# A change to a kernel

A Trainium2 kernel in raw Bass for eight cores. Each change is traced through the code before it is run; then its result is given, and at the end why.

## The inputs

From the reference program:

~~~python
D_MODEL = 1024
BATCH = 8
SEQ = 2048
DEPTH = 1
GRID_W = 64
MEM_LEN = 256
NA_HEADS = 8
NA_HEAD_DIM = 64
NA_WIDTH = NA_HEADS * NA_HEAD_DIM
NA_KH_MAX = 8
NA_KW = 16
NA_QB = 16
NA_KB = 32
HG_HEADS = 4
HG_KDIM = 128
HG_VDIM = 128
HG_QK = HG_HEADS * HG_KDIM
HG_V = HG_HEADS * HG_VDIM
HG_CHUNK = 64
MEM_HEADS = 4
MEM_HEAD_DIM = 128
MEM_WIDTH = MEM_HEADS * MEM_HEAD_DIM
N_BRANCH = 3
D_FF = 4 * D_MODEL
ALPHA = (2.0 * DEPTH) ** 0.25
BETA = (8.0 * DEPTH) ** -0.25
LN_EPS = 1e-5
RMS_EPS = 1e-6
_IN_SIZES = (NA_WIDTH, NA_WIDTH, NA_WIDTH, HG_QK, HG_V, HG_V, HG_QK, HG_QK, MEM_WIDTH, N_BRANCH * D_MODEL)
_IN_COL_SCALE = (1.0, 1.0, BETA, 1.0, BETA, 1.0, 1.0, 1.0, 1.0, 1.0)
IN_COLS = sum(_IN_SIZES)
def setup_inputs(seed: int = 0) -> dict:
    key = jax.random.key(seed)
    ks = jax.random.split(key, 20)
    f32 = jnp.float32
    nrm = lambda k, shape, s: jax.random.normal(k, shape, f32) * s
    col_scale = jnp.asarray(np.concatenate([np.full(n, s, np.float32) for n, s in zip(_IN_SIZES, _IN_COL_SCALE)]))
    mem_kv_scale = jnp.concatenate([jnp.ones((MEM_WIDTH,), f32), jnp.full((MEM_WIDTH,), BETA, f32)])
    return {
        "x": nrm(ks[0], (BATCH, SEQ, D_MODEL), 1.0),
        "mem": nrm(ks[1], (BATCH, MEM_LEN, D_MODEL), 1.0),
        "ln_emb_g": 1.0 + nrm(ks[2], (D_MODEL,), 0.02),
        "ln_emb_b": nrm(ks[3], (D_MODEL,), 0.02),
        "w_in": nrm(ks[4], (DEPTH, D_MODEL, IN_COLS), D_MODEL ** -0.5) * col_scale,
        "na_rpb": nrm(ks[5], (DEPTH, NA_HEADS, 2 * NA_KH_MAX - 1, 2 * NA_KW - 1), 0.02),
        "hg_lb_logits": nrm(ks[6], (2, DEPTH + 1, HG_QK), 0.5),
        "hg_norm_g": 1.0 + nrm(ks[7], (DEPTH, HG_V), 0.02),
        "w_mem_kv": nrm(ks[8], (DEPTH, D_MODEL, 2 * MEM_WIDTH), D_MODEL ** -0.5) * mem_kv_scale,
        "w_branch_na": nrm(ks[9], (DEPTH, NA_WIDTH, D_MODEL), BETA * NA_WIDTH ** -0.5),
        "w_branch_hg": nrm(ks[10], (DEPTH, HG_V, D_MODEL), BETA * HG_V ** -0.5),
        "w_branch_mem": nrm(ks[11], (DEPTH, MEM_WIDTH, D_MODEL), BETA * MEM_WIDTH ** -0.5),
        "w_out": nrm(ks[12], (DEPTH, D_MODEL, D_MODEL), BETA * D_MODEL ** -0.5),
        "ln1_g": 1.0 + nrm(ks[13], (DEPTH, D_MODEL), 0.02),
        "ln1_b": nrm(ks[14], (DEPTH, D_MODEL), 0.02),
        "w_ff1": nrm(ks[15], (DEPTH, D_MODEL, D_FF), BETA * D_MODEL ** -0.5),
        "w_ff2": nrm(ks[16], (DEPTH, D_FF, D_MODEL), BETA * D_FF ** -0.5),
        "ln2_g": 1.0 + nrm(ks[17], (DEPTH, D_MODEL), 0.02),
        "ln2_b": nrm(ks[18], (DEPTH, D_MODEL), 0.02),
    }
~~~

## The kernel

This version passes the check below. Parts that the changes do not touch are left out, as marked.

~~~python
import numpy as np
from contextlib import ExitStack
import concourse.bass as bass
import concourse.mybir as mybir
from concourse.bass_utils import run_bass_kernel_spmd
F32 = mybir.dt.float32
BF16 = mybir.dt.bfloat16
AF = mybir.ActivationFunctionType
ALU = mybir.AluOpType
T = 2048
D = 1024
NT = 16
# ... lines 13 to 16 left out
class Arena:
    def __init__(self, big, cap_bytes):
        self.big = big
        self.cap = cap_bytes
    def at(self, off, shape, dt):
        n = 1
        for s in shape[1:]:
            n *= s
        esz = 4 if dt == F32 else 2
        assert off % 4 == 0
        assert off + n * esz <= self.cap, (off, shape, self.cap)
        ap = self.big[:, off // 2: off // 2 + n * esz // 2]
        if dt == F32:
            ap = ap.bitcast(F32)
        if len(shape) == 3:
            ap = ap.rearrange("p (a b) -> p a b", a=shape[1])
        elif len(shape) == 4:
            ap = ap.rearrange("p (a b c) -> p a b c", a=shape[1], b=shape[2])
        if shape[0] != 128:
            ap = ap[0:shape[0]]
        return ap
# ... lines 38 to 42 left out
        self.top = lo
    def alloc(self, shape, dt):
        n = 1
        for s in shape[1:]:
            n *= s
        nbytes = n * (4 if dt == F32 else 2)
        nbytes = (nbytes + 63) // 64 * 64
        off = self.top
        assert off + nbytes <= self.hi, ("arena overflow", off, nbytes, self.hi)
        self.top += nbytes
        return self.a.at(off, shape, dt)
# ... lines 54 to 61 left out
def _na_mask_tile(j, c):
    rs = lambda r: int(np.clip(r - 4, 0, 24))
    m = np.full((128, 128), NEG, np.float32)
    kc = np.arange(64)[:, None]
    qc = np.arange(64)[None, :]
    c0 = np.clip(qc - 8, 0, 48)
# ... lines 68 to 78 left out
    kc = np.arange(64)[:, None]
# ... lines 80 to 116 left out
CAP = 211968
KB = 1024
class Eng:
# ... lines 120 to 123 left out
    def wait_ge(self, sem, value):
        if value <= 0 or self.passed.get(sem.name, 0) >= value:
            return
        if self.held is not None:
            self.e.wait_ge(self.held[0], self.held[1])
        self.held = (sem, value)
        self.passed[sem.name] = value
    def go(self, ins, sem=None):
        if self.held is not None:
            ins._wait_ge(self.held[0], self.held[1])
            self.held = None
        if sem is not None:
            ins.then_inc(sem, 1)
    def dma(self, out, in_, sem):
        if self.held is not None:
            self.e.wait_ge(self.held[0], self.held[1])
            self.held = None
        self.e.dma_start(out=out, in_=in_).then_inc(sem, 16)
def build_program():
    nc = bass.Bass("TRN2", target_bir_lowering=False)
    def din(name, shape):
        return nc.dram_tensor(name, list(shape), F32, kind="ExternalInput").ap()
    x_d = din("x", [T, D])
    mem_d = din("mem", [256, D])
    lnp_d = din("lnp", [6, D])
# ... lines 149 to 156 stand in the diff
    w_ff1_d = din("w_ff1", [D, 4096])
    w_ff2_d = din("w_ff2", [4096, D])
    ident_d = din("ident", [128, 128])
    hgm_d = din("hgm", [2, 128, 128])
    nab_d = din("nab", [8, 128, 896])
    nam_d = din("nam", [128, 2688])
    lbl_d = din("lbl", [128, 16])
    hgn_d = din("hgn", [128, 4])
    lnpT_d = din("lnpT", [128, 48])
    y_d = nc.dram_tensor("y", [T, D], F32, kind="ExternalOutput").ap()
    with ExitStack() as stack:
        big = stack.enter_context(nc.sbuf_tensor("big", [128, CAP // 2], BF16))
        pp = [stack.enter_context(nc.psum_tensor(f"pp{i}", [128, 1024], F32)) for i in range(4)]
        A = Arena(big, CAP)
        pe, act, dve, pool, sp = Eng(nc.tensor), Eng(nc.scalar), Eng(nc.vector), Eng(nc.gpsimd), Eng(nc.sync)
        def bank(k):
            return pp[k // 2][:, (k % 2) * 512:(k % 2) * 512 + 512]
        def sem(name):
            return stack.enter_context(nc.semaphore(name))
        def wsrc(ap):
            return ap.rearrange("(c p) n -> p c n", p=128)
        cb = Bump(A, 0, 12 * KB)
        ident = cb.alloc([128, 128], F32)
# ... lines 180 to 185 left out
        identb = cb.alloc([128, 128], BF16)
# ... lines 187 to 189 left out
        rec_s = [cb.alloc([128, 8], F32) for _ in range(4)]
# ... lines 191 to 195 left out
        RA, RB, RC, RD, TOP = 20 * KB, 52 * KB, 100 * KB, 132 * KB, CAP
        x0T = A.at(RA, [128, 8, T], BF16)
# ... lines 198 to 202 left out
        y_memT = A.at(RB + 32 * KB, [128, 4, T], BF16)
        ph = Bump(A, RC, TOP)
        wbuf = [ph.alloc([128, 8, 640], BF16) for _ in range(2)]
        ph_mark = ph.top
# ... lines 207 to 220 left out
        HGQ, HGF, HGB, HGO = 0, 1, 2, 3
        hp = Bump(A, RC, TOP)
# ... lines 223 to 233 left out
        hx = Bump(A, RB + 32 * KB, RB + 48 * KB)
        Sbf = [hx.alloc([128, 32, 128], BF16) for _ in range(2)]
        hy = Bump(A, 12 * KB, 20 * KB)
        Rr = [hy.alloc([128, 8, 128], F32) for _ in range(2)]
        hz = Bump(A, cb.top, 12 * KB)
        At = [hz.alloc([128, 2, 2, 128], BF16) for _ in range(2)]
        on = hz.alloc([128, 4, 128], F32)
        Xh = hp.alloc([128, 1024], F32)
        eT = [[hp.alloc([128, 32], F32) for _ in range(2)] for _ in range(2)]
# ... lines 243 to 256 stand in the diff
        sg = [p3.alloc([128, 512], F32) for _ in range(2)]
        macc = [p3.alloc([128, 512], F32) for _ in range(2)]
        tmpm = [p3.alloc([128, 512], F32) for _ in range(2)]
        wmg, wmb = [None, None], [None, None]
        for k in (1, 0):
            wmg[k] = p3.alloc([128, 8, 384], BF16)
            wmb[k] = p3.alloc([128, 4, 384], BF16)
        x1 = [A.at((179 + 4 * i if i < 7 else 171 + 4 * (i - 7) if i < 9 else 151 + 4 * (i - 9) if i < 14
                    else 92 + 4 * (i - 14)) * KB, [128, D], F32) for i in range(NT)]
# ... lines 266 to 276 left out
        d_const, d_gb = sem("d_const"), sem("d_gb")
        g_eps, v_lb, a_lb, v_om = sem("g_eps"), sem("v_lb"), sem("a_lb"), sem("v_om")
        d_x0 = [sem(f"d_x0_{i}") for i in range(NX)]
        d_id, v_g0, v_x0 = sem("d_id"), sem("v_g0"), sem("v_x0")
        v_st0, v_ag0, a_sq0, v_rc0, v_nm0 = (sem(n) for n in ("v_st0", "v_ag0", "a_sq0", "v_rc0", "v_nm0"))
        a_ln0, p_tr0, a_x0T = sem("a_ln0"), sem("p_tr0"), sem("a_x0T")
        d_wna = [sem(f"d_wna{i}") for i in range(3)]
        d_mask, d_nab = sem("d_mask"), [sem("d_nab0"), sem("d_nab1")]
        g_ones, p_naw, a_nae, g_bias = sem("g_ones"), sem("p_naw"), sem("a_nae"), sem("g_bias")
        p_sc, v_sc, a_pT, p_av, a_av = (sem(n) for n in ("p_sc", "v_sc", "a_pT", "p_av", "a_av"))
        v_rcn, v_yst, p_yna, a_yna = (sem(n) for n in ("v_rcn", "v_yst", "p_yna", "a_yna"))
        d_whs, d_whv = [sem(f"d_whs{i}") for i in range(4)], sem("d_whv")
        g_scm, p_hgw, a_hge, g_idb = sem("g_scm"), sem("p_hgw"), sem("a_hge"), sem("g_idb")
        a_G, g_K, v_I, a_X, v_kt, a_E, v_qt, g_eT = (sem(n) for n in (
            "a_G", "g_K", "v_I", "a_X", "v_kt", "a_E", "v_qt", "g_eT"))
        g_vz, d_vb, p_T, a_T, p_kv, v_R, g_S = (sem(n) for n in ("g_vz", "d_vb", "p_T", "a_T", "p_kv", "v_R", "g_S"))
# ... lines 293 to 301 stand in the diff
        d_wo, d_g1, p_o3, v_o3 = sem("d_wo"), sem("d_g1"), sem("p_o3"), sem("v_o3")
        v_st1, v_ag1, a_sq1, v_rc1, v_g1 = (sem(n) for n in ("v_st1", "v_ag1", "a_sq1", "v_rc1", "v_g1"))
        v_x1, a_x1b, p_tr1, a_x1T = (sem(n) for n in ("v_x1", "a_x1b", "p_tr1", "a_x1T"))
        d_w1, d_w2, d_g2 = [sem("d_w1_0"), sem("d_w1_1")], [sem(f"d_w2_{i}") for i in range(3)], sem("d_g2")
        p_f, a_rl, v_h, p_y, v_y = (sem(n) for n in ("p_f", "a_rl", "v_h", "p_y", "v_y"))
        v_st2, v_ag2, a_sq2, v_rc2, v_g2 = (sem(n) for n in ("v_st2", "v_ag2", "a_sq2", "v_rc2", "v_g2"))
        v_out, d_y = sem("v_out"), sem("d_y")
# ... lines 309 to 315 left out
        for tb in range(1, 4):
# ... lines 317 to 320 left out
        na_order = [x[1:] for x in start_order if x[0] == "p"]
        def na_group(tb, r):
            return na_order.index((tb, r))
        na_heads = [(hb, h, j) for hb in range(4) for h in (2 * hb, 2 * hb + 1) for j in range(NT)]
        HV0, HV1 = 10, 6
# ... lines 326 to 333 stand in the diff
        hg_tiles = []
        for m in range(8):
            hg_tiles += [7 - m, 8 + m] if m % 2 == 0 else [7 - m, 8 + m]
        def hg_slot(i):
            b = (7 - i) // 2 if i < 8 else (i - 8) // 2
# ... lines 339 to 345 left out
        def Q(ap, qr):
            return ap[:, qr * 512:(qr + 1) * 512]
# ... lines 348 to 383 left out
        def sp_program():
            for i in range(NT):
                sp.wait_ge(v_x0, i - NX + 1)
# ... lines 387 to 395 left out
            sp.dma(namask, nam_d, d_mask)
            for h in range(8):
                sp.wait_ge(g_bias, 5 * (h - 1))
                sp.dma(nabias[h % 2], nab_d[h], d_nab[h % 2])
            for h in range(4):
                sp.wait_ge(p_kv, 16 * h)
                sp.wait_ge(a_hge, 28)
                sp.wait_ge(g_vz, 1)
# ... lines 404 to 417 stand in the diff
                    sp.wait_ge(g_m, 64)
                elif i >= 7:
                    sp.wait_ge(p_br, 84)
                if i == 9:
                    sp.dma(g1, lnp_d[2:3, :].to_broadcast([128, D]), d_g1)
                    sp.dma(b1, lnp_d[3:4, :].to_broadcast([128, D]), d_g1)
                sp.dma(x1[i], x_d[i * 128:(i + 1) * 128, :], d_x1[i])
            sp.wait_ge(v_r3, 16)
            sp.dma(g2, lnp_d[4:5, :].to_broadcast([128, D]), d_g2)
            sp.dma(b2, lnp_d[5:6, :].to_broadcast([128, D]), d_g2)
            for i in range(NT):
                sp.wait_ge(v_out, i + 1)
                sp.dma(y_d[i * 128:(i + 1) * 128, :], x1[i], d_y)
            sp.e.wait_ge(d_y, 16 * NT)
        def pool_program():
# ... lines 433 to 459 left out
            def load_w(kind, h):
                pool.wait_ge(p_hgw, hg_index(kind, h - 1, 3) + 1)
# ... lines 462 to 467 left out
            def hg_eT(h, d):
                pool.wait_ge(a_E, 2 * (2 * h + d) + 2)
                pool.wait_ge(g_S, 16 * (h - 1))
# ... lines 471 to 479 left out
            pool.go(e.memset(vblk, 0.0), g_vz)
            for qr in range(4):
                hg_K(0, 0, qr)
            hg_eT(0, 0)
            for qr in range(4):
# ... lines 485 to 491 stand in the diff
                    load_w(HGF, 1)
                    load_w(HGB, 1)
                    load_w(HGQ, 1)
                for k in range(8):
                    n = 4 if k < 7 else 3
                    for d in range(2):
                        pool.wait_ge(v_R, 62 * h + 2 * (4 * k + n - 1) + d + 1)
                        pool.wait_ge(g_eT, 2 * h + d + 1)
# ... lines 500 to 506 left out
                if h + 1 < 4:
                    load_w(HGO, h + 1)
                    if h + 2 < 4:
                        load_w(HGF, h + 2)
                    hg_eT(h + 1, 0)
# ... lines 512 to 531 stand in the diff
                if 1 <= j and j + 1 < 8:
                    pool.wait_ge(p_br, 12 * j)
                    pool.dma(wmg[(j + 1) % 2], wsrc(w_mg_d[j + 1]), d_wm[(j + 1) % 2])
                    pool.dma(wmb[(j + 1) % 2], wsrc(w_mb_d[j + 1]), d_wm[(j + 1) % 2])
                for tb in range(4):
# ... lines 537 to 562 left out
        def pe_program():
            e = nc.tensor
            def x0_T(i):
                bk = bank(6 + i % 2).bitcast(BF16)
# ... lines 567 to 569 left out
                for kc in range(8):
                    pe.go(e.transpose(out=bk[:, kc * 128:(kc + 1) * 128], in_=xb[i % 4][:, kc * 128:(kc + 1) * 128],
                                      identity=identb), p_tr0 if kc == 7 else None)
            def na_proj(tb, r):
                g = na_group(tb, r)
                bk = bank(g % 6)
# ... lines 576 to 614 left out
            for hb in range(4):
# ... lines 616 to 621 left out
                for j4 in range(4):
                    n = 4 * hb + j4
                    bk = bank(6 + n % 2)
                    pe.wait_ge(v_yst, hb + 1)
                    pe.wait_ge(a_yna, n - 1)
                    for q in range(4):
                        pe.go(e.transpose(out=bk[:, q * 128:(q + 1) * 128], in_=yst[:, j4 * 4 + q, :], identity=ident),
                              p_yna if q == 3 else None)
            pe.wait_ge(a_yna, 16)
            def hg_proj(kind, h, n):
# ... lines 632 to 645 stand in the diff
                    pe.go(m, p_hgw if kc == 7 else None)
            def hg_T(h, b):
                if b == 1 and h >= 1:
                    pe.wait_ge(v_y3, 4 * h)
                elif b >= 1:
                    pe.wait_ge(a_T, 4 * h + b)
                elif h >= 1:
                    pe.wait_ge(v_y3, 4 * h - 1)
                pe.wait_ge(g_idb, 1)
                pe.wait_ge(v_kt, 2 * (2 * h) + 1 + b // 2)
                pe.wait_ge(v_kt, 2 * (2 * h + 1) + 1 + b // 2)
                bk = bank(5).bitcast(BF16)
# ... lines 658 to 663 left out
            def hg_KV(h, n):
                pe.wait_ge(a_T, 4 * h + n // 4 + 1)
                pe.wait_ge(d_vb, 32 * (h + 1))
                if n < 2:
                    pe.wait_ge(v_At, 8 * h)
                else:
                    pe.wait_ge(v_R, 62 * h + 4 * (n - 1))
# ... lines 671 to 675 left out
            def hg_A(h, m):
                if m < 2:
                    pe.wait_ge(v_R, 62 * h + 60 + 2 * m)
                else:
                    pe.wait_ge(v_At, 8 * h + m - 1)
                pe.wait_ge(v_qt, 4 * h + 4)
# ... lines 682 to 688 left out
            def hg_O(h, m):
                for s in range(2):
                    i = hg_tiles[2 * m + s]
                    b, place = hg_slot(i)
                    pe.wait_ge(v_At, 8 * h + m + 1)
                    pe.wait_ge(a_on, 4 * h + b - 1)
                    pe.wait_ge(g_S, 16 * h + max(2 * ((2 * i) // 4) + 1, 2 * ((31 - 2 * i - 1) // 4) + 2))
# ... lines 696 to 708 left out
            def hg_yT(h, b):
                pe.wait_ge(a_on, 4 * h + b + 1)
# ... lines 711 to 714 left out
                else:
                    pe.wait_ge(v_y3, 4 * h + b)
# ... lines 717 to 729 left out
            for h in range(4):
                hg_T(h, 0)
                for n in range(NT):
                    hg_KV(h, n)
                    if n < 4 and h + 1 < 4:
                        hg_proj(HGF, h + 1, n)
                    if n % 4 == 1 and n < 13:
                        if n == 1 and h >= 1:
                            hg_yT(h - 1, 3)
# ... lines 739 to 744 stand in the diff
                        hg_A(h, m + 1)
                    hg_O(h, m)
# ... lines 747 to 818 stand in the diff
                for tb in range(4):
                    for b in range(3):
                        n = 12 * j + 3 * tb + b
                        tsl = slice(tb * 512, (tb + 1) * 512)
                        pe.wait_ge(a_gate, n - 3)
                        for kc in range(8):
                            pe.go(e.matmul(out=bank((2 * n) % 8), lhsT=wmg[j % 2][:, kc, b * 128:(b + 1) * 128],
                                           rhs=x0T[:, kc, tsl], start=(kc == 0), stop=(kc == 7)),
# ... lines 827 to 836 left out
            for x in tail_order:
                b, n = tail_bank[x], tail_cnt[x]
                bk = bank(b)
                if b in last:
                    pe.wait_ge(last[b][0], last[b][1])
                if x[0] == "o":
                    _, i, hf = x
# ... lines 844 to 857 left out
                elif x[0] == "f":
                    _, g, fb, tb = x
# ... lines 860 to 866 left out
                else:
                    _, g, i, hf = x
# ... lines 869 to 877 left out
        def act_program():
            e = nc.scalar
            def copy(out, in_, s, func=AF.Copy, scale=1.0):
                act.go(e.activation(out=out, in_=in_, func=func, scale=scale), s)
            act.wait_ge(g_eps, 2)
            def ln0_sqrt(i):
                act.wait_ge(v_ag0, i + 1)
                act.go(e.activation(out=lnst[:, i, 2:3], in_=lnst[:, i, 1:2], func=AF.Sqrt, bias=epsln[:, 0:1],
                                    scale=1.0), a_sq0)
# ... lines 887 to 890 left out
            def na_evict(tb, r):
                g = na_group(tb, r)
                act.wait_ge(p_naw, g + 1)
                bk = bank(g % 6)
                if r < 8:
                    copy((qT if r < 4 else kT)[:, r % 4, tb * 512:(tb + 1) * 512], bk, a_nae,
                         scale=(0.125 if r < 4 else 1.0))
# ... lines 898 to 909 left out
            for hb in range(4):
                u0 = 32 * hb
                for u in range(u0, u0 + 34):
# ... lines 913 to 917 left out
                    if u >= u0 + 2:
# ... lines 919 to 921 left out
                        copy(ystraw[:, na_heads[k][2], na_heads[k][1] % 2, :], bank(6 + k % 2)[:, 0:66], a_av)
                for j4 in range(4):
                    n = 4 * hb + j4
                    act.wait_ge(p_yna, n + 1)
                    copy(y_naT[:, hb, j4 * 512:(j4 + 1) * 512], bank(6 + n % 2), a_yna)
            def hg_evict(kind, h, n):
                G = hg_index(kind, h, n)
                act.wait_ge(p_hgw, G + 1)
# ... lines 930 to 935 stand in the diff
                elif kind == HGO:
                    act.wait_ge(v_y3, 4 * h)
                    copy(Q(sogT, n), bk, a_hge, func=AF.Silu)
                else:
                    act.wait_ge(v_kt, 2 * (2 * h + (kind == HGB)))
                    copy(Q(sK, n), bk, a_hge, func=AF.Sigmoid)
            def hg_G(h, d, qr):
                col = d * 4 + h
                act.wait_ge(a_hge, hg_index(HGF if d == 0 else HGB, h, qr) + 1)
                act.wait_ge(v_om, 1)
                act.wait_ge(a_lb, 1)
                act.wait_ge(v_qt, 2 * (2 * h + d))
                act.wait_ge(g_eT, 2 * h + d)
                act.go(e.activation(out=Q(GI, qr), in_=Q(sK, qr), func=AF.Ln, bias=lbv[:, col:col + 1],
                                    scale=omv[:, col:col + 1]), a_G)
            def hg_X(h, d, j):
                n = 2 * (2 * h + d) + j
                act.wait_ge(v_I, n + 1)
                act.wait_ge(v_kt, n)
                copy(Xh, H2(GI, half_of(d, j)), a_X, func=AF.Exp, scale=-1.0)
            def hg_E(h, d, j):
                act.wait_ge(v_I, 2 * (2 * h + d) + j + 1)
                copy(H2(GI, half_of(d, j)), H2(GI, half_of(d, j)), a_E, func=AF.Exp)
# ... lines 959 to 962 left out
            def hg_norm(h, b):
                B = 4 * h + b
                bk = bank(6 + b % 2)
                act.wait_ge(p_o, 2 * B + 2)
                for q in range(4):
                    act.go(e.activation(out=junk[:, q, :], in_=bk[:, q * 128:(q + 1) * 128], func=AF.Square,
                                        accum_out=ssq[B % 2][:, q:q + 1]), a_sq if q == 3 else None)
                act.wait_ge(a_sq, B + 1)
                act.go(e.activation(out=rsd[B % 2], in_=ssq[B % 2], func=AF.Ln, bias=epsrms[:, 0:1], scale=1.0 / 128.0),
                       a_rl1)
                act.wait_ge(a_rl1, B + 1)
                act.go(e.activation(out=rsd[B % 2], in_=rsd[B % 2], func=AF.Exp, scale=-0.5), a_rsd)
                act.wait_ge(a_rsd, B + 1)
                act.wait_ge(p_yT, B)
                for q in range(4):
                    act.go(e.activation(out=on[:, q, :], in_=bk[:, q * 128:(q + 1) * 128], func=AF.Copy,
                                        scale=rsd[B % 2][:, q:q + 1]), a_on if q == 3 else None)
# ... lines 980 to 999 left out
            for h in range(4):
                more = h + 1 < 4
                hg_ktok(h, 0)
                for n in range(4):
                    if more:
                        hg_evict(HGF, h + 1, n)
                    if n == 1:
                        hg_ktok(h, 1)
# ... lines 1008 to 1017 stand in the diff
                        hg_E(h + 1, 0, j)
                    for n in range(4):
                        hg_evict(HGQ, h + 1, n)
                    for n in range(4):
# ... lines 1022 to 1063 stand in the diff
            for n in range(96):
                act.wait_ge(p_gate, n + 1)
                act.wait_ge(v_m, n - 1)
                copy(sg[n % 2], bank((2 * n) % 8), a_gate, func=AF.Sigmoid)
            def relu(x):
                n = tail_cnt[x]
# ... lines 1070 to 1076 left out
            for i in range(NT + 2):
# ... lines 1078 to 1086 left out
                if i < NT:
                    act.wait_ge(v_ag1, i + 1)
                    act.go(e.activation(out=lncol(i % 6, 14), in_=lncol(i % 6, 13), func=AF.Sqrt, bias=epsln[:, 0:1],
                                        scale=1.0), a_sq1)
# ... lines 1091 to 1095 left out
            for i in range(NT):
                act.wait_ge(v_ag2, i + 1)
                act.go(e.activation(out=lncol(i % 6, 14), in_=lncol(i % 6, 13), func=AF.Sqrt, bias=epsln[:, 0:1],
                                    scale=1.0), a_sq2)
        def dve_program():
            e = nc.vector
            def tt(out, in0, in1, op, s):
                dve.go(e.tensor_tensor(out=out, in0=in0, in1=in1, op=op), s)
# ... lines 1104 to 1135 left out
            for hb in range(4):
                for u in range(32 * hb, 32 * hb + 32):
                    _, h, j = na_heads[u]
# ... lines 1139 to 1169 left out
            def hg_qt(h, d, j):
                hv = half_of(d, j)
                dve.wait_ge(a_E, 2 * (2 * h + d) + j + 1)
                dve.wait_ge(a_hge, hg_index(HGQ, h, 2 * hv + 1) + 1)
                dve.wait_ge(p_o, 8 * (h - 1))
                tt(H2(qt[h % 2][d], hv), H2(q32, hv), H2(GI, hv), ALU.mult, v_qt)
            def hg_states(h, n):
                for si in range(2):
# ... lines 1178 to 1180 left out
                    for d in range(2):
# ... lines 1182 to 1184 left out
                        dve.wait_ge(g_S, 16 * h + (2 * ((o - 8) // 4) + d + 1 if o >= 8 else 0))
                        if o == 0:
                            dve.go(e.tensor_copy(out=Rr[d][:, 0, :], in_=kv), v_R)
                        else:
                            dve.wait_ge(g_eT, 2 * h + d + 1)
                            dve.wait_ge(v_R, 62 * h + 2 * (o - 1) + d + 1)
# ... lines 1191 to 1193 left out
            def hg_mask(h, m):
                dve.wait_ge(p_A, 8 * h + m + 1)
                dve.wait_ge(p_o, 8 * h + m - 1)
# ... lines 1197 to 1200 left out
            def hg_y(h, b):
                dve.wait_ge(p_yT, 4 * h + b + 1)
                dve.wait_ge(a_hge, hg_index(HGO, h, 3) + 1)
# ... lines 1204 to 1213 left out
            for h in range(4):
                more = h + 1 < 4
# ... lines 1216 to 1223 left out
                for m in range(8):
# ... lines 1225 to 1230 left out
                    if m in (4, 6):
                        hg_y(h, (m - 4) // 2)
                    if more and m in (6, 7):
                        hg_kt(h + 1, 1, m - 6)
                if more:
                    for j in range(2):
# ... lines 1237 to 1251 stand in the diff
                dve.go(e.scalar_tensor_tensor(out=x1[k], in0=x1[k], scalar=lnst[:, k, 0:1], in1=gbuf, op0=ALU.subtract,
                                              op1=ALU.mult), v_rg)
                dve.wait_ge(v_rg, k + 1)
                dve.go(e.scalar_tensor_tensor(out=x1[k], in0=x1[k], scalar=lnst[:, k, 3:4], in1=bbuf, op0=ALU.mult,
                                              op1=ALU.add), v_r3)
# ... lines 1257 to 1280 left out
            def square(x):
                n = tail_cnt[x]
                _, g, fb, tb = x
# ... lines 1284 to 1287 left out
            def add_y(x):
                n = tail_cnt[x]
                _, g, i, hf = x
                xa = x1[i][:, hf * 512:(hf + 1) * 512]
                bk = bank(tail_bank[x])
# ... lines 1293 to 1319 left out
            for x in tail_order[tail_order.index(("f", 0, 0, 3)):]:
                if x[0] == "f":
                    square(x)
                else:
                    add_y(x)
                    _, g, i, hf = x
# ... lines 1326 to 1337 left out
def _prep_shared(inp):
    f = lambda a: np.ascontiguousarray(np.asarray(a, dtype=np.float32))
    w_in = f(inp["w_in"])[0]
    sh = {}
    sh["lnp"] = f(np.stack([inp["ln_emb_g"], inp["ln_emb_b"], inp["ln1_g"][0], inp["ln1_b"][0],
                            inp["ln2_g"][0], inp["ln2_b"][0]], axis=0))
    rows = lambda w: w.reshape(8, 128, w.shape[1]).transpose(1, 0, 2).reshape(128, 8 * w.shape[1])
    sh["w_na"] = f(np.stack([rows(w_in[:, 512 * i:512 * (i + 1)]) for i in range(3)]))
    part = lambda w: w.reshape(8, 128, w.shape[1]).transpose(1, 0, 2).reshape(128, 8 * w.shape[1])
# ... lines 1347 to 1354 stand in the diff
        mg.append(np.concatenate([w_in[:, 4608 + b * 1024 + j * 128: 4608 + b * 1024 + (j + 1) * 128]
                                  for b in range(3)], axis=1))
        mb.append(np.concatenate([np.asarray(wbr[b])[:, j * 128:(j + 1) * 128] for b in range(3)], axis=1))
    sh["w_mg"] = f(np.stack(mg, axis=0))
    sh["w_mb"] = f(np.stack(mb, axis=0))
    sh["w_out"] = f(inp["w_out"][0])
    sh["w_ff1"] = f(inp["w_ff1"][0])
    sh["w_ff2"] = f(inp["w_ff2"][0])
# ... lines 1363 to 1373 left out
def kernel(**inputs):
# ... lines 1375 to 1377 left out
    sh = _prep_shared(inputs)
# ... lines 1379 to 1390 left out
~~~

## The check

Each version is built for the chip and then run in the instruction-level simulator with its race detector on. The run must end, and the outputs must be finite and agree with the reference within bounds. A version can fail by a data race, a semaphore race, a deadlock, NaN or inf, wrong values, a read of memory that it has not written, or a refusal by the build. The simulator fills memory that was never written with NaN and refuses most reads of bytes that still belong to an earlier tile. The race detector takes semaphore waits and drains, with what follows from them, as order. Queue order serves between TensorE's matmuls and transposes, except in the row-tile case below; on another engine it does not order a compute instruction's write after an earlier compute instruction's read, whatever the distance. It also counts as data races, when nothing orders them, two engines on one PSUM bank and 32-partition quadrant, reads included; two matmuls from different row tiles of one tiling mode into one bank and quadrant; and two Pool instructions in which different Q7 cores both read or both write the same 16 partitions, the cores being counted from each operand's start partition. A wait on an engine's compute instruction covers its earlier compute instructions. Most reads of SBUF or PSUM bytes last written under another tensor's name are refused, padding included.

## Change 1, to the kernel above

~~~diff
--- before.py
+++ after.py
@@ -149,8 +149,8 @@
     w_na_d = din("w_na", [3, 128, 4096])
     w_hgs_d = din("w_hgs", [4, 4, 128, 1024])
     w_hgv_d = din("w_hgv", [128, 4096])
-    w_mq_d = din("w_mq", [D, 512])
-    w_mkv_d = din("w_mkv", [D, 1024])
+    w_mq_d = din("w_mq", [128, 4096])
+    w_mkv_d = din("w_mkv", [2, 128, 4096])
     w_mg_d = din("w_mg", [8, D, 384])
     w_mb_d = din("w_mb", [8, 512, 384])
     w_out_d = din("w_out", [D, D])
@@ -243,14 +243,16 @@
         ssq = [hp.alloc([128, 4], F32) for _ in range(2)]
         rsd = [hp.alloc([128, 4], F32) for _ in range(2)]
         junk = hz.alloc([128, 4, 128], BF16)
-        ph.top = ph_mark
-        memst = [ph.alloc([128, D], F32) for _ in range(2)]
-        memT = ph.alloc([128, 8, 256], BF16)
-        kmT = ph.alloc([128, 4, 256], BF16)
-        vma = ph.alloc([128, 2, 4, 130], BF16)
-        qmT = ph.alloc([128, 4, T], BF16)
-        pm = [ph.alloc([128, 8, 512], BF16) for _ in range(2)]
-        ystm = [ph.alloc([128, 512], F32) for _ in range(2)]
+        memst = [A.at(RC + 56 * KB + 4 * KB * i, [128, D], F32) for i in range(2)]
+        wmk, wmv = A.at(RC + 40 * KB, [128, 8, 512], BF16), A.at(RC + 48 * KB, [128, 8, 512], BF16)
+        wmq = A.at(RC + 64 * KB, [128, 8, 512], BF16)
+        memT = Xh.bitcast(BF16).rearrange("p (a b) -> p a b", a=8)
+        kmT = A.at(RC, [128, 4, 256], BF16)
+        vma = A.at(RC + 2 * KB, [128, 2, 4, 130], BF16)
+        qmT = [A.at(RC + o * KB, [128, T], BF16) for o in (80, 84, 40, 44)]
+        pm = [A.at(RC + (16 + 8 * i) * KB, [128, 8, 512], BF16) for i in range(2)]
+        ybm = [A.at(RC + 32 * KB + KB * i, [128, 512], BF16) for i in range(3)]
+        rcm = [A.at(RC + 35 * KB + 64 * i, [128, 2], F32) for i in range(2)]
         mergedT = A.at(RC, [128, 8, T], BF16)
         wout = A.at(RD, [128, 8, D], BF16)
         p3 = Bump(A, 149 * KB, 179 * KB)
@@ -293,9 +295,8 @@
         p_A, v_At, p_o, a_sq, a_rl1, a_rsd, a_on, p_yT, v_y3 = (sem(n) for n in (
             "p_A", "v_At", "p_o", "a_sq", "a_rl1", "a_rsd", "a_on", "p_yT", "v_y3"))
         d_wkv, d_wmq, d_mem = [sem("d_wk"), sem("d_wv")], sem("d_wmq"), [sem("d_mem0"), sem("d_mem1")]
-        g_one2, p_mT, a_mT, p_mk, a_mk = (sem(n) for n in ("g_one2", "p_mT", "a_mT", "p_mk", "a_mk"))
-        p_ms, a_pm, p_mo, v_mr, v_ym, p_ymT, a_ymT = (sem(n) for n in (
-            "p_ms", "a_pm", "p_mo", "v_mr", "v_ym", "p_ymT", "a_ymT"))
+        g_one2, p_ms, a_pm, p_mo, v_mr, v_ym, p_ymT, a_ymT = (sem(n) for n in (
+            "g_one2", "p_ms", "a_pm", "p_mo", "v_mr", "v_ym", "p_ymT", "a_ymT"))
         d_wm = [sem("d_wm0"), sem("d_wm1")]
         p_gate, p_br, a_gate, v_m, g_m = (sem(n) for n in ("p_gate", "p_br", "a_gate", "v_m", "g_m"))
         d_x1, a_gs, v_rg, v_r3 = [sem(f"d_x1_{i}") for i in range(NT)], sem("a_gs"), sem("v_rg"), sem("v_r3")
@@ -326,8 +327,10 @@
         def hg_index(kind, h, n):
             if kind == "v":
                 return 8 + n if n < HV0 else 12 + n
+            if kind in ("mt", "mk", "mv", "mq"):
+                return {"mt": 76, "mk": 84, "mv": 88, "mq": 90}[kind] + n
             if kind == HGO:
-                return 28 + 16 * h + n + (4 if h < 3 else 0)
+                return 28 + 16 * h + n + 4
             if h == 0:
                 return {HGQ: 0, HGF: 4, HGB: 8 + HV0}[kind] + n
             return 28 + 16 * (h - 1) + {HGF: 0, HGQ: 8, HGB: 12}[kind] + n
@@ -404,14 +407,16 @@
                 for sub in range(2):
                     sp.dma(vblk[sub * 64:sub * 64 + 64, :, sub * 128:sub * 128 + 128],
                            vh[sub * 64:sub * 64 + 64, :, h * 128:(h + 1) * 128], d_vb)
-            sp.wait_ge(p_yT, 16)
-            sp.wait_ge(p_hgw, 80)
-            sp.wait_ge(v_y3, 16)
+            sp.wait_ge(g_eT, 8)
+            sp.wait_ge(v_qt, 16)
+            for mc in range(2):
+                sp.dma(memst[mc], mem_d[mc * 128:(mc + 1) * 128, :], d_mem[mc])
+            sp.wait_ge(v_R, 62 * 4)
+            sp.wait_ge(g_S, 64)
             sp.dma(gbuf, lnp_d[0:1, :].to_broadcast([128, D]), d_gb)
             sp.dma(bbuf, lnp_d[1:2, :].to_broadcast([128, D]), d_gb)
-            for mc in range(2):
-                sp.dma(memst[mc], mem_d[mc * 128:(mc + 1) * 128, :], d_mem[mc])
-            sp.wait_ge(p_ymT, 16)
+            sp.wait_ge(p_ms, 32)
+            sp.wait_ge(v_y3, 16)
             for i in range(NT):
                 if i >= 9:
                     sp.wait_ge(p_br, 96)
@@ -485,7 +490,16 @@
                 hg_K(0, 1, qr)
             hg_eT(0, 1)
             for h in range(4):
-                if h >= 1 and h < 3:
+                if h == 3:
+                    pool.wait_ge(v_qt, 16)
+                    pool.wait_ge(v_kt, 16)
+                    pool.wait_ge(p_o, 24)
+                    pool.dma(wmk.rearrange("p c n -> p (c n)"), w_mkv_d[0], d_wkv[0])
+                    pool.dma(wmv.rearrange("p c n -> p (c n)"), w_mkv_d[1], d_wkv[1])
+                    pool.dma(wmq.rearrange("p c n -> p (c n)"), w_mq_d, d_wmq)
+                    pool.wait_ge(p_hgw, hg_index(HGB, 3, 3) + 1)
+                    pool.go(e.memset(vma[:, :, :, 128:130], 1.0), g_one2)
+                elif h >= 1:
                     load_w(HGB, h + 1)
                     load_w(HGQ, h + 1)
                 elif h == 0:
@@ -512,20 +526,12 @@
                     for qr in range(4):
                         hg_K(h + 1, 1, qr)
                     hg_eT(h + 1, 1)
-            pool.wait_ge(p_hgw, 80)
-            pool.wait_ge(a_hge, 80)
-            pool.wait_ge(p_yT, 16)
-            pool.wait_ge(v_y3, 16)
-            pool.go(e.memset(vma[:, :, :, 128:130], 1.0), g_one2)
-            pool.dma(wbuf[0][:, :, 0:512], wsrc(w_mkv_d[:, 0:512]), d_wkv[0])
-            pool.dma(wbuf[1][:, :, 0:512], wsrc(w_mkv_d[:, 512:1024]), d_wkv[1])
-            pool.wait_ge(p_mk, 4)
-            pool.dma(wbuf[0][:, :, 0:512], wsrc(w_mq_d), d_wmq)
-            pool.wait_ge(p_ymT, 16)
-            pool.wait_ge(a_ymT, 16)
+            pool.wait_ge(p_hgw, 106)
+            pool.wait_ge(p_A, 32)
             for j in range(2):
                 pool.dma(wmg[j], wsrc(w_mg_d[j]), d_wm[j])
                 pool.dma(wmb[j], wsrc(w_mb_d[j]), d_wm[j])
+            pool.wait_ge(p_ms, 32)
             for hf in range(2):
                 pool.dma(wout[:, :, hf * 512:(hf + 1) * 512], wsrc(w_out_d[:, hf * 512:(hf + 1) * 512]), d_wo)
             for j in range(8):
@@ -632,14 +638,36 @@
                 G = hg_index(kind, h, n)
                 bk = bank(G % 3)
                 pe.wait_ge(a_hge, G - 2)
+                if kind == "mt":
+                    mc, half = n // 2, n % 2
+                    pe.wait_ge(d_mem[mc], 16)
+                    for q in range(4):
+                        kc = half * 4 + q
+                        pe.go(e.transpose(out=bk[:, q * 128:(q + 1) * 128], in_=memst[mc][:, kc * 128:(kc + 1) * 128],
+                                          identity=ident), p_hgw if q == 3 else None)
+                    return
                 if kind == "v":
                     pe.wait_ge(d_whv, 16)
+                elif kind in ("mk", "mv"):
+                    pe.wait_ge(d_wkv[kind == "mv"], 16)
+                    pe.wait_ge(a_hge, hg_index("mt", 3, 3) + 1)
+                elif kind == "mq":
+                    pe.wait_ge(d_wmq, 16)
                 else:
                     pe.wait_ge(d_whs[kind], 16 * (h + 1))
                 for kc in range(8):
                     if kind == "v":
                         m = e.matmul(out=bk, lhsT=x0T[:, kc, n * 128:(n + 1) * 128], rhs=whv[:, kc, :],
                                      start=(kc == 0), stop=(kc == 7))
+                    elif kind == "mk":
+                        m = e.matmul(out=bk[:, 0:256], lhsT=wmk[:, kc, n * 128:(n + 1) * 128], rhs=memT[:, kc, :],
+                                     start=(kc == 0), stop=(kc == 7))
+                    elif kind == "mv":
+                        m = e.matmul(out=bk, lhsT=memT[:, kc, n * 128:(n + 1) * 128], rhs=wmv[:, kc, :],
+                                     start=(kc == 0), stop=(kc == 7))
+                    elif kind == "mq":
+                        m = e.matmul(out=bk, lhsT=wmq[:, kc, (n // 4) * 128:(n // 4 + 1) * 128],
+                                     rhs=x0T[:, kc, (n % 4) * 512:(n % 4 + 1) * 512], start=(kc == 0), stop=(kc == 7))
                     else:
                         m = e.matmul(out=bk, lhsT=whs[kind][:, kc, :], rhs=x0T[:, kc, n * 512:(n + 1) * 512],
                                      start=(kc == 0), stop=(kc == 7))
@@ -739,6 +767,14 @@
                         hg_T(h, n // 4 + 1)
                     if 5 <= n < 9:
                         hg_proj(HGO, h, n - 5)
+                    if h == 3 and n in (2, 3):
+                        hg_proj("mt", 3, 2 * (n - 2))
+                        hg_proj("mt", 3, 2 * (n - 2) + 1)
+                    if h == 3 and n in (10, 11):
+                        hg_proj("mk", 3, 2 * (n - 10))
+                        hg_proj("mk", 3, 2 * (n - 10) + 1)
+                    if h == 3 and n in (13, 14):
+                        hg_proj("mv", 3, n - 13)
                 hg_A(h, 0)
                 for m in range(8):
                     if m + 1 < 8:
@@ -747,72 +783,54 @@
                     if h + 1 < 4 and m < 4:
                         for n in range(2 * (m % 2), 2 * (m % 2) + 2):
                             hg_proj(HGQ if m < 2 else HGB, h + 1, n)
+                    if h == 3:
+                        hg_proj("mq", 3, 2 * m)
+                        hg_proj("mq", 3, 2 * m + 1)
                     if m in (3, 5, 7):
                         hg_yT(h, (m - 3) // 2)
             hg_yT(3, 3)
-            pe.wait_ge(a_hge, 80)
+            def mem_scores(tb, hd):
+                k = 4 * tb + hd
+                pe.wait_ge(a_pm, k - 1)
+                for mc in range(2):
+                    pe.go(e.matmul(out=pp[k % 2][:, mc * 512:(mc + 1) * 512], lhsT=kmT[:, hd, mc * 128:(mc + 1) * 128],
+                                   rhs=qmT[hd][:, tb * 512:(tb + 1) * 512], start=True, stop=True), p_ms)
+            def mem_out(i):
+                tb, q = i // 4, i % 4
+                for hp in range(2):
+                    o = 2 * i + hp
+                    pe.wait_ge(a_pm, 4 * tb + 2 * hp + 2)
+                    pe.wait_ge(v_ym, o - 1)
+                    for hd in (2 * hp, 2 * hp + 1):
+                        for mc in range(2):
+                            pe.go(e.matmul(out=bank(4 + o % 2)[:, (hd % 2) * 130:(hd % 2) * 130 + 130],
+                                           lhsT=pm[tb % 2][:, hd * 2 + mc, q * 128:(q + 1) * 128], rhs=vma[:, mc, hd, :],
+                                           start=(mc == 0), stop=(mc == 1)), p_mo if mc == 1 and hd % 2 == 1 else None)
+            def mem_T(i):
+                pe.wait_ge(v_ym, 2 * i + 2)
+                pe.wait_ge(a_ymT, i // 2 - 1)
+                for hd in range(4):
+                    c0 = hd * 256 + (i % 2) * 128
+                    pe.go(e.transpose(out=bank(6 + (i // 2) % 2).bitcast(BF16)[:, c0:c0 + 128],
+                                      in_=ybm[i % 3][:, hd * 128:(hd + 1) * 128], identity=identb),
+                          p_ymT if hd == 3 else None)
+            pe.wait_ge(a_hge, 106)
+            pe.wait_ge(v_At, 32)
+            pe.wait_ge(a_on, 16)
             pe.wait_ge(v_y3, 16)
-            pe.wait_ge(a_on, 16)
-            pe.wait_ge(v_At, 32)
-            for n in range(4):
-                mc, half = n // 2, n % 2
-                pe.wait_ge(d_mem[mc], 16)
-                for q in range(4):
-                    kc = half * 4 + q
-                    pe.go(e.transpose(out=bank(4 + n)[:, q * 128:(q + 1) * 128], in_=memst[mc][:, kc * 128:(kc + 1) * 128],
-                                      identity=ident), p_mT if q == 3 else None)
-            pe.wait_ge(a_mT, 4)
-            for n in range(6):
-                bk = bank(n % 4)
-                pe.wait_ge(a_mk, n - 3)
-                pe.wait_ge(d_wkv[0 if n < 4 else 1], 16)
-                for kc in range(8):
-                    if n < 4:
-                        m = e.matmul(out=bk[:, 0:256], lhsT=wbuf[0][:, kc, n * 128:(n + 1) * 128], rhs=memT[:, kc, :],
-                                     start=(kc == 0), stop=(kc == 7))
-                    else:
-                        m = e.matmul(out=bk, lhsT=memT[:, kc, (n - 4) * 128:(n - 3) * 128], rhs=wbuf[1][:, kc, 0:512],
-                                     start=(kc == 0), stop=(kc == 7))
-                    pe.go(m, p_mk if kc == 7 else None)
-            pe.wait_ge(d_wmq, 16)
-            for g in range(16):
-                hd, tb = g // 4, g % 4
-                n = 6 + g
-                pe.wait_ge(a_mk, n - 3 if g < 4 else n - 7)
-                bk = bank([4, 5, 6, 7, 0, 1, 2, 3][g % 8])
-                for kc in range(8):
-                    pe.go(e.matmul(out=bk, lhsT=wbuf[0][:, kc, hd * 128:(hd + 1) * 128],
-                                   rhs=x0T[:, kc, tb * 512:(tb + 1) * 512], start=(kc == 0), stop=(kc == 7)),
-                          p_mk if kc == 7 else None)
-            pe.wait_ge(a_mk, 22)
             pe.wait_ge(g_one2, 1)
-            for tb in range(4):
-                for n in range(8):
-                    hd, mc = n // 2, n % 2
-                    s = 8 * tb + n
-                    pe.wait_ge(a_pm, s - 3)
-                    pe.go(e.matmul(out=bank(s % 4), lhsT=kmT[:, hd, mc * 128:(mc + 1) * 128],
-                                   rhs=qmT[:, hd, tb * 512:(tb + 1) * 512], start=True, stop=True), p_ms)
-                pe.wait_ge(a_pm, 8 * tb + 8)
-                for q in range(4):
-                    i = tb * 4 + q
-                    for hd in range(4):
-                        n = 5 * i + hd
-                        o = 4 * i + hd
-                        pe.wait_ge(v_ym, o - 3 if hd == 3 or i == 0 else o - 2)
-                        pe.wait_ge(a_ymT, i - 1 if hd == 3 else i)
-                        for mc in range(2):
-                            pe.go(e.matmul(out=bank(4 + n % 4)[:, 0:130],
-                                           lhsT=pm[tb % 2][:, hd * 2 + mc, q * 128:(q + 1) * 128], rhs=vma[:, mc, hd, :],
-                                           start=(mc == 0), stop=(mc == 1)), p_mo if mc == 1 else None)
-                    n = 5 * i + 4
-                    pe.wait_ge(v_ym, 4 * i + 4)
-                    for k in range(4):
-                        pe.go(e.transpose(out=bank(4 + n % 4)[:, k * 128:(k + 1) * 128],
-                                          in_=ystm[i % 2][:, k * 128:(k + 1) * 128], identity=ident),
-                              p_ymT if k == 3 else None)
-            pe.wait_ge(a_ymT, 16)
-            pe.wait_ge(v_ym, 64)
+            for hd in range(4):
+                mem_scores(0, hd)
+            for i in range(NT):
+                if i + 4 < NT:
+                    mem_scores(i // 4 + 1, i % 4)
+                mem_out(i)
+                if i >= 1:
+                    mem_T(i - 1)
+            mem_T(NT - 1)
+            pe.wait_ge(a_ymT, 8)
+            pe.wait_ge(v_ym, 32)
+            pe.wait_ge(a_pm, 16)
             yTs = [y_naT, y_hgT, y_memT]
             for j in range(8):
                 pe.wait_ge(d_wm[j % 2], 32 * (j // 2 + 1))
@@ -930,6 +948,15 @@
                 bk = bank(G % 3)
                 if kind == "v":
                     copy(vh[:, n, :], bk, a_hge)
+                elif kind == "mt":
+                    copy(memT[:, (n % 2) * 4:(n % 2) * 4 + 4, (n // 2) * 128:(n // 2 + 1) * 128],
+                         bk.rearrange("p (a b) -> p a b", a=4), a_hge)
+                elif kind == "mk":
+                    copy(kmT[:, n, :], bk[:, 0:256], a_hge)
+                elif kind == "mv":
+                    copy(vma[:, n, :, 0:128], bk.rearrange("p (h d) -> p h d", h=4), a_hge)
+                elif kind == "mq":
+                    copy(Q(qmT[n // 4], n % 4), bk, a_hge)
                 elif kind == HGQ:
                     act.wait_ge(v_qt, 4 * h)
                     copy(Q(q32, n), bk, a_hge, func=AF.Silu)
@@ -1008,10 +1035,18 @@
                 if more:
                     for qr in range(4):
                         hg_G(h + 1, 0, qr)
+                else:
+                    for n in range(4):
+                        hg_evict("mt", h, n)
                 hg_ktok(h, 2)
                 for n in range(4):
                     hg_evict(HGO, h, n)
                 hg_ktok(h, 3)
+                if not more:
+                    for n in range(4):
+                        hg_evict("mk", h, n)
+                    for n in range(2):
+                        hg_evict("mv", h, n)
                 if more:
                     for j in range(2):
                         hg_X(h + 1, 0, j)
@@ -1022,42 +1057,31 @@
                         hg_evict(HGB, h + 1, n)
                     for qr in range(4):
                         hg_G(h + 1, 1, qr)
-                hg_norm(h, 0)
-                if more:
-                    hg_X(h + 1, 1, 0)
-                    hg_E(h + 1, 1, 0)
-                hg_norm(h, 1)
-                if more:
-                    hg_X(h + 1, 1, 1)
-                    hg_E(h + 1, 1, 1)
-                hg_norm(h, 2)
-                hg_norm(h, 3)
-            for n in range(4):
-                mc, half = n // 2, n % 2
-                act.wait_ge(p_mT, n + 1)
-                copy(memT[:, half * 4:half * 4 + 4, mc * 128:(mc + 1) * 128],
-                     bank(4 + n).rearrange("p (a b) -> p a b", a=4), a_mT)
-            for n in range(6):
-                act.wait_ge(p_mk, n + 1)
-                if n < 4:
-                    copy(kmT[:, n, :], bank(n % 4)[:, 0:256], a_mk)
-                else:
-                    copy(vma[:, n - 4, :, 0:128], bank(n % 4).rearrange("p (h d) -> p h d", h=4), a_mk)
-            for g in range(16):
-                hd, tb = g // 4, g % 4
-                act.wait_ge(p_mk, 6 + g + 1)
-                copy(qmT[:, hd, tb * 512:(tb + 1) * 512], bank([4, 5, 6, 7, 0, 1, 2, 3][g % 8]), a_mk)
-            for tb in range(4):
-                for n in range(8):
-                    s = 8 * tb + n
-                    act.wait_ge(p_ms, s + 1)
-                    act.wait_ge(p_mo, 16 * (tb - 1))
-                    copy(pm[tb % 2][:, n, :], bank(s % 4), a_pm, func=AF.Exp, scale=128.0 ** -0.5)
-                for q in range(4):
-                    i = tb * 4 + q
-                    act.wait_ge(p_ymT, i + 1)
-                    copy(y_memT[:, 0:4, i * 128:(i + 1) * 128],
-                         bank(4 + (5 * i + 4) % 4).rearrange("p (a b) -> p a b", a=4), a_ymT)
+                for b in range(4):
+                    if not more:
+                        for n in range(4 * b, 4 * b + 4):
+                            hg_evict("mq", h, n)
+                    hg_norm(h, b)
+                    if more and b < 2:
+                        hg_X(h + 1, 1, b)
+                        hg_E(h + 1, 1, b)
+            def mem_exp(k):
+                act.wait_ge(p_ms, 2 * k + 2)
+                act.wait_ge(p_mo, 8 * (k // 4 - 1))
+                copy(pm[(k // 4) % 2].rearrange("p a n -> p (a n)")[:, (k % 4) * 1024:(k % 4 + 1) * 1024], pp[k % 2][:, :], a_pm,
+                     func=AF.Exp, scale=128.0 ** -0.5)
+            def mem_evict(t):
+                act.wait_ge(p_ymT, 2 * t + 2)
+                copy(y_memT[:, 0:4, t * 256:(t + 1) * 256],
+                     bank(6 + t % 2).bitcast(BF16).rearrange("p (a b) -> p a b", a=4), a_ymT)
+            for k in range(4):
+                mem_exp(k)
+            for i in range(NT):
+                if i + 4 < NT:
+                    mem_exp(i + 4)
+                if i >= 3 and i % 2 == 1:
+                    mem_evict((i - 3) // 2)
+            mem_evict(7)
             act.wait_ge(d_gb, 64)
             for t in (gbuf, bbuf):
                 copy(t, t, a_gs, scale=ALPHA)
@@ -1237,15 +1261,15 @@
                         hg_qt(h + 1, 1, j)
                 hg_y(h, 2)
             hg_y(3, 3)
-            for o in range(64):
-                i, hd = o // 4, o % 4
-                bk = bank(4 + (5 * i + hd) % 4)
+            for o in range(32):
+                i, hp = o // 2, o % 2
+                av = bank(4 + o % 2)[:, 0:260].rearrange("p (h d) -> p h d", h=2)
                 dve.wait_ge(p_mo, o + 1)
-                dve.wait_ge(p_ymT, i - 1)
-                dve.go(e.reciprocal(out=rec_s[hd][:, 1:2], in_=bk[:, 128:129]), v_mr)
+                dve.go(e.reciprocal(out=rcm[o % 2].unsqueeze(2), in_=av[:, :, 128:129]), v_mr)
                 dve.wait_ge(v_mr, o + 1)
-                dve.go(e.tensor_scalar(out=ystm[i % 2][:, hd * 128:(hd + 1) * 128], in0=bk[:, 0:128],
-                                       scalar1=rec_s[hd][:, 1:2], scalar2=None, op0=ALU.mult), v_ym)
+                dve.wait_ge(p_ymT, i - 2)
+                tt(ybm[i % 3][:, hp * 256:(hp + 1) * 256].rearrange("p (h d) -> p h d", h=2), av[:, :, 0:128],
+                   rcm[o % 2].unsqueeze(2).to_broadcast([128, 2, 128]), ALU.mult, v_ym)
             def resid(k):
                 dve.wait_ge(a_gs, 2)
                 dve.wait_ge(d_x1[k], 16)
@@ -1347,8 +1371,9 @@
     sh["w_hgs"] = f(np.stack([np.stack([part(w_in[:, base + h * 128: base + (h + 1) * 128])
                                         for base in (1536, 3072, 3584, 2560)]) for h in range(4)]))
     sh["w_hgv"] = f(part(w_in[:, 2048:2560]))
-    sh["w_mq"] = f(w_in[:, 4096:4608])
-    sh["w_mkv"] = f(inp["w_mem_kv"][0])
+    sh["w_mq"] = f(part(w_in[:, 4096:4608]))
+    w_kv = f(inp["w_mem_kv"])[0]
+    sh["w_mkv"] = f(np.stack([part(w_kv[:, 0:512]), part(w_kv[:, 512:1024])]))
     wbr = [inp["w_branch_na"][0], inp["w_branch_hg"][0], inp["w_branch_mem"][0]]
     mg, mb = [], []
     for j in range(8):
~~~

### Trace

1. The diff, hunk by hunk.
- Inputs: `w_mq`, `w_mkv` reshaped to row-packed forms; `_prep_shared` packs them.
- SBUF: memory-branch buffers move to fixed offsets from `RC`; `memT` reuses `Xh`; `ybm` and `rcm` are new; `qmT` is split in four.
- Semaphores: `p_mT`, `a_mT`, `p_mk`, `a_mk` go; `p_hgw`/`a_hge` now carry the mt, mk, mv and mq groups.
- `hg_index`: new kinds, and HGO gets +4 for every head.
- SP: `memst`, `gbuf` and `x1` loads get new gates.
- Pool: weights load at `h == 3`; the tail gates become `p_hgw` 106, `p_A` 32, then `p_ms` 32 before `wout`.
- PE: projections inside head 3, then a pipelined scores/AV/transpose loop on banks 0-3, 4-5, 6-7.
- ACT: matching evictions, `mem_exp`, `mem_evict`.
- DVE: 32 normalising steps into `ybm`.

2. Does the shared group numbering match issue order? HGB of head 3 is 28+32+12+n = 72..75. On PE in head 3: mt at n=2,3 is 76..79; HGO at n=5..8 is 28+48+n+4 = 80..83; mk at n=10,11 is 84..87; mv is 88, 89; mq over m=0..7 is 90..105. The total is 106. For head 2, HGF 60..63, HGO 64..67, HGQ 68..71, HGB 72..75. ACT evicts mt, HGO, mk, mv, mq in the same sequence. The numbering agrees.

3. Can the mq interleave deadlock? PE's mq n waits for the eviction of mq n-3. ACT evicts mq 4b..4b+3 before `hg_norm(3, b)`. At m=3, mq7 waits for eviction of mq4, which follows norm 0; norm 0 needs `p_o` 26, reached at m=1. At m=5, mq11 waits for mq8, behind norm 1, needing `p_o` 28 (m=3) and `p_yT` 13 (the yT at m=3). At m=7, mq15 waits for mq12, behind norm 2, needing `p_o` 30 and `p_yT` 14 from m=5. Norm 3 needs mq15 and the yT of m=7. Every wait looks backward, so no cycle shows here.

4. Is `memT` safe over `Xh`? 1024 fp32 is 2048 bf16, which is 8 by 256. mt needs `d_mem`, whose DMA waits `v_qt` 16; DVE issues the last `hg_kt` before the last `hg_qt`, so the `Xh` readers are finished. mk waits `a_hge` 80, the full `memT`. Closed.

5. Weights at `h == 3`: `wmk` at RC+40..48 KiB, `wmv` 48..56, `wmq` 64..72, gated by `v_qt` 16, `v_kt` 16 and `p_o` 24. The earlier tenants' allocations (lines 223 to 233) are left out, so only the gates can be read. `qmT[2]` and `qmT[3]` at 40..48 overwrite `wmk` after ACT waits for an mq group issued on PE after all mk matmuls. The Trainium skill's tensor-engine page states that matmuls complete in program order, so that overwrite is ordered. `vma` spans 2*4*130*2 = 2080 bytes; its memset columns 128:130 are disjoint from the ACT columns 0:128, and PE waits both `g_one2` 1 and `a_hge` 106.

6. PSUM in the new loop. Score k writes both banks of `pp[k % 2]` after `a_pm` ≥ k-1; two tiles later the exp has read it. `mem_out` step o uses bank 4+o%2 and waits `v_ym` ≥ o-1, which covers the reader of step o-2. Its two groups in one bank run one after the other in disjoint columns; the second start clears bits, not data. `mem_T(i)` uses bank 6+(i//2)%2: i=4 waits `a_ymT` 1. Bf16 columns hd*256+(i%2)*128 fill 1024 elements, one bank. The two-bank exp reads wait for both score increments. No collision here.

7. `ybm` reuse: DVE step i waits `p_ymT` ≥ i-2 before writing `ybm[i % 3]`, i.e. mem_T(i-3) done. `mem_T` waits `v_ym` 2i+2. `pm[tb%2]` is rewritten only after `p_mo` ≥ 8(tb-1). DVE takes one PSUM tensor and one SBUF broadcast in `tt`, which is legal.

8. SP: `gbuf` waits `v_R` 248 and `g_S` 64, the last state updates. `x1[0]` at 179 KiB onward starts after `p_ms` 32. `qmT[0]` and `qmT[1]` lie at RC+80..88 = 180..188 KiB, read only by scores; `p_ms` reaches 16*2 = 32 after the last score. The printed tenants there are finished.

9. Pool tail, first part: `wmg`, `wmb` fill 161..179 KiB, that is RC+61..79, over `memst` and `wmq`, and perhaps older tiles. `p_hgw` 106 is mq15, issued after the last `hg_O`, so those PE readers are done. `qmT[0]` starts at 180 KiB, beyond the end.

10. Pool tail, second part:
`pool.wait_ge(p_ms, 32)` then `pool.dma(wout[:, :, hf * 512:(hf + 1) * 512], ...)`.
`wout` is `A.at(RD, [128, 8, D], BF16)` with RD = 132 KiB: 8*1024*2 = 16384 bytes, 132..148 KiB. What else lives there? `qmT[2]`, `qmT[3]` at 140..148, whose score reads are covered by 32. But `ybm[i]` is at RC+32 KiB + i KiB = 132, 133, 134 KiB, and `rcm` starts at 135 KiB. All lie inside `wout`.

11. When does `p_ms` reach 32? PE runs `mem_scores(0, hd)` four times (8 counts), then in trip i issues score i+4. Trip 0 brings 10, trip 11 brings score 15 and count 32. In trip 11 `mem_out(11)` follows the scores, and `mem_T(10)` after it; trips 12..15 remain. DVE still writes `ybm[11%3=2]`, then `ybm[0]`, `[1]`, `[2]`, `[0]` for i=12..15, and PE reads them in `mem_T(10)` through `mem_T(15)`. `rcm` is written and read alongside.

12. Could another wait hold the `wout` DMA behind those? The Pool queue holds `p_hgw` 106, `p_A` 32 and the `wmg` DMAs before; none depends on `v_ym` or `p_ymT`. The former waits `p_ymT` 16 and `a_ymT` 16 are removed. Nor do PE or DVE wait for `d_wo` in the memory loop. So hf=0 writes 132..133 and 134..135 KiB, and hf=1 writes 133..134 and 135..136 KiB, unordered against the DVE writes and PE transposes of the last five tiles. No line closes this.

13. Weighing: the numbering, deadlock, PSUM and `x1` suspicions close on the lines named. The `wout` load against `ybm` and `rcm` is unordered on every schedule, and the bytes coincide exactly. Wrong values may follow as well, since late memory outputs could be replaced by weights, but the detector should meet the overlap first. The forecast is a data race.

Verdict before the run: it fails with a data race (chance of passing: 4 in 100).

### Result

The version failed with a data race.

~~~text
RaceCondition: Single-core race (core 0)
WRITE(big) without proper synchronization with prior op WRITE(big) that updates d_wo to 16, but this WRITE only waited on d_wo >= 0. The prior op is SDMA packets on SWDGE queue 0 (qPoolDynamic) engines 0,1,2,3,4,5,6,7,8,9,10,11,12,13,14,15 (#27 on engine 0).
Prior Instruction I-388 :  PL DMACopy out=[dt.bfloat16@big_set+67584:[[105984, 128], [1024, 8], [1, 512]]] in=[dt.float32@w_out_set:[[1024, 128], [131072, 8], [1, 512]]] queue=qPoolDynamic mode=Copy oob_is_err=True cce_op=AluOpType.bypass single_packet=False ant_dge_precooked=False  update:S[d_wo]+=16
Current Instruction I-10343 : DVE TensorTensor wait:S[p_ymT]>=9 out=[dt.bfloat16@big_set+68608:[[105984, 128], [1, 256]]] in=[dt.float32@pp2_set:[[1024, 128], [130, 2], [1, 128]], dt.float32@big_set+34560:[[52992, 128], [1, 2], [0, 128]]] op=AluOpType.mult  update:S[v_ym]++1
~~~

## Trying a fix

Steps 10 to 12 found this. The DMA with `d_wo` is `hf` 0 of `wout`, from 132 KiB; the DVE write at element 68608 is `ybm[2]`, 134 KiB, at `i` = 11 (`p_ymT` 9). The load must follow the last `ybm` and `rcm` accesses.

~~~diff
--- before.py
+++ after.py
@@ -532,5 +532,5 @@
                 pool.dma(wmg[j], wsrc(w_mg_d[j]), d_wm[j])
                 pool.dma(wmb[j], wsrc(w_mb_d[j]), d_wm[j])
-            pool.wait_ge(p_ms, 32)
+            pool.wait_ge(p_ymT, 16)
             for hf in range(2):
                 pool.dma(wout[:, :, hf * 512:(hf + 1) * 512], wsrc(w_out_d[:, hf * 512:(hf + 1) * 512]), d_wo)
~~~

`p_ymT` 16 follows the last `ybm` reads. `mem_T(15)` itself waited for `v_ym` 32, so the `ybm` writes and `rcm` accesses are done, and all scores precede it on PE. The memory loop waits for nothing behind this Pool wait, so no cycle arises. The remaining risk is a second fault that this one hid: the `wmg` or `x1` loads over tiles placed by left-out lines, or the values. That seems smaller than the chance of a pass. Chance of passing: 82 in 100.

The patched version passed the check.

The pass confirms the new gate in the simulator; the patched version was not run on a chip. The patch cures the fault: the load follows `mem_T(15)`, and with it the last accesses to `ybm` and `rcm`. It gives up the overlap of the `wout` load with the rest of trip 11 and with trips 12 to 15. The code shows another place to mend: the placement of the two buffers inside `wout`. No run tested the other hunks alone.

## Why change 1 failed

The rule that decides the case is the check's: a DMA's access and an engine's access to the same bytes, one of them a write, that no wait or drain orders are a race. Before the change, the tail gate at the end of the memory branch protected the `wout` load from all of that branch's tiles. A count of scores cannot stand for it, because DVE and PE work on later than the scores.

The Trainium skill's architecture page calls unsynchronised access to the same memory a real hazard, so a chip can lose weights of `wout` or normalised rows.

The trace in hindsight. The forecast was right. Steps 10 to 12 decided it, and the reported write is the one that step 11 lists first, "`ybm[11%3=2]`".

One count is false. Step 12 says "the last five tiles". The PE waits before score 15 reach only `v_ym` 20, so the DVE writes o=20 and 21 of tile 10 are unordered too, and `mem_T(10)` to `mem_T(15)` are six transpose calls: six tiles. The list of DVE writes in step 11 omits the same tile 10, which goes to `ybm[1]`. In step 2 the ranges given "For head 2" hold for the loop pass `h` = 2: of them only HGO 64..67 is head 2's own, and the rest are head 3's projections, issued in that pass.

Step 5 rested in part on left-out allocations and said so; the patched version's pass is consistent with those gates and with the numbering and semaphore steps, in the simulator.

To carry over. When a phase is pipelined and the gate of a later load is moved to an earlier semaphore, list every buffer inside the load's byte range and check that the waits before the load, taken together, cover the last access to each one, not only to the buffer the semaphore was chosen for.
